# A change to a kernel

A Trainium2 kernel in raw Bass. Each change is traced through the code before it is run; then its result is given, and at the end why.

## The inputs

From the reference program:

~~~python
D_MODEL = 2048
BATCH = 1
SEQ = 256
DEPTH = 1
HEAD_DIM = 128
HEADS = 4
GROUP_W = HEADS * HEAD_DIM
D_MIX = 4 * GROUP_W
N_SOFTMAX_HEADS = 2 * HEADS
MLSTM_CHUNK = 64
MLSTM_CONV = 4
MOBA_BLOCK = 256
MOBA_TOPK = 3
MOBA_QC = 16
RET_CHUNK = 128
NSA_CMP_LEN = 32
NSA_CMP_STRIDE = 16
NSA_SEL_BLOCK = 64
NSA_SEL_TOPN = 4
NSA_WINDOW = 512
NSA_QC = 32
WIN_QBLOCK = 128
N_GROUPS = 4
EXPERTS_PER_GROUP = 8
N_EXPERTS = N_GROUPS * EXPERTS_PER_GROUP
TOP_K_IN_GROUP = 2
D_EXPERT = 512
MOE_BLOCK = 128
NORM_EPS = 1e-6
NEG = -1e30
BIG = 1e9
D_IN = sum(w for _, w in IN_LAYOUT)
kernel_name = 'hybrid_mlstm_moba_retnet_nsa_hmoe'
_drawn_inputs = setup_inputs
def setup_inputs(seed: int = 0) -> dict:
    key = jax.random.key(seed)
    keys = iter(jax.random.split(key, 40))
    def nrm(shape, scale):
        return jax.random.normal(next(keys), shape, jnp.float32) * scale
    L, D, H, DH = DEPTH, D_MODEL, HEADS, HEAD_DIM
    f_bias = jnp.linspace(3.0, 6.0, H, dtype=jnp.float32)[None, :] + nrm((L, H), 0.1)
    return {
        'x': nrm((BATCH, SEQ, D), 1.0),
        'c': nrm((BATCH, D), 1.0),
        'norm1_g': 1.0 + nrm((L, D), 0.02),
        'norm2_g': 1.0 + nrm((L, D), 0.02),
        'ada_w': nrm((L, D, 6 * D), 0.5 * D ** -0.5),
        'ada_b': nrm((L, 6 * D), 0.01),
        'w_in': nrm((L, D, D_IN), D ** -0.5),
        'mlstm_gate_b': jnp.stack([nrm((L, H), 0.1), f_bias], axis=1),
        'mlstm_conv_w': nrm((L, MLSTM_CONV, 2 * GROUP_W), MLSTM_CONV ** -0.5),
        'mlstm_out_g': 1.0 + nrm((L, DH), 0.02),
        'moba_qk_g': 1.0 + nrm((L, 2, DH), 0.02),
        'ret_out_g': 1.0 + nrm((L, DH), 0.02),
        'nsa_q_g': 1.0 + nrm((L, DH), 0.02),
        'nsa_k_g': 1.0 + nrm((L, 3, DH), 0.02),
        'nsa_cmp_pos': nrm((L, 2, NSA_CMP_LEN, DH), 0.02),
        'nsa_cmp_w1': nrm((L, 2, NSA_CMP_LEN * DH, DH), (NSA_CMP_LEN * DH) ** -0.5),
        'nsa_cmp_w2': nrm((L, 2, DH, DH), DH ** -0.5),
        'w_out': nrm((L, D_MIX, D), D_MIX ** -0.5),
        'router_g_w': nrm((L, D, N_GROUPS), D ** -0.5),
        'router_g_b': nrm((L, N_GROUPS), 0.01),
        'router_e_w': nrm((L, D, N_EXPERTS), D ** -0.5),
        'router_e_b': nrm((L, N_EXPERTS), 0.01),
        'exp_w1': nrm((L, N_EXPERTS, D, D_EXPERT), D ** -0.5),
        'exp_w3': nrm((L, N_EXPERTS, D, D_EXPERT), D ** -0.5),
        'exp_w2': nrm((L, N_EXPERTS, D_EXPERT, D), D_EXPERT ** -0.5),
    }
def setup_inputs(seed=0):
    import zlib
    import numpy as np
    out = dict(_drawn_inputs(seed))
    spreads = {}
    factors = {'norm1_g': 7.024,
     'norm2_g': 5.386,
     'ada_b': 5.35,
     'mlstm_out_g': 8.0,
     'moba_qk_g': 8.0,
     'ret_out_g': 8.0,
     'nsa_q_g': 8.0,
     'nsa_k_g': 8.0,
     'nsa_cmp_pos': 8.0,
     'router_g_b': 8.0,
     'router_e_b': 8.0}
    for name, (base, spread) in spreads.items():
        noise = np.random.default_rng([zlib.crc32(name.encode()), seed]).standard_normal(out[name].shape)
        drawn = base * np.exp(spread * noise) if base else spread * noise
        out[name] = jnp.asarray(drawn.astype(out[name].dtype))
    for name, factor in factors.items():
        out[name] = (out[name] * factor).astype(out[name].dtype)
    return out
~~~

## The kernel

This version passes the check below. Parts that the changes do not touch are left out, as marked.

~~~python
from contextlib import ExitStack
import numpy as np
import concourse.bass as bass
from concourse import mybir
F32 = mybir.dt.float32
I32 = mybir.dt.int32
ALU = mybir.AluOpType
ACT = mybir.ActivationFunctionType
AX = mybir.AxisListType.X
P = 128
D = 2048
T = 256
TT = T // P
KT = D // P
# ... lines 15 to 17 left out
NE = 32
NG = 4
EPG = NE // NG
# ... lines 21 to 47 left out
ADA = ADA_FIRST + ADA_LATER
# ... lines 49 to 79 left out
STREAM = ([('ada', n) for n in range(len(ADA_FIRST))]
          + [(s if s != 'cmp_hid' else 'cmp', a) for s, a in ORDER if s in ('chunk', 'ada', 'cmp_hid')]
          + [('wout', n) for n in range(D // 512)])
RING = 4
HALF = 8 * 512
PER_GROUP = 24
EXPERT_BASE = 2 * len(STREAM)
SEMAPHORES = (
# ... lines 88 to 95 left out
    "hid_ready", "cmp_projected", "kc_normed", "turned_ready", "kc_turned", "kct_ready", "cmp_scores_done",
    "cmp_exp", "cmp_p_turned", "cmp_pT_ready", "cmp_pv_done", "normed", "kc_read", "vc_ready",
    "cmp_scores_read", "scores_read", "m_o_read", "yT_ready_m", "turned", "cmp_y", "o_read", "exp_done",
    "p_turned", "pT_ready", "o_done", "gate_rows_ready", "hsel_ready", "m_cols_turned", "conv_done",
# ... lines 100 to 106 stand in the diff
    "group_arg", "group_exp", "pair_arg", "pair_exp", "e_ready", "dve_step", "hid_read", "r_o_read",
    "dve_loop_step",
)
def constants():
# ... lines 111 to 115 left out
    put('ident', np.eye(P))
# ... lines 117 to 119 left out
    put('iota', np.tile(np.arange(32), (P, 1)))
# ... lines 121 to 134 left out
def build_program(nc, a, out):
    with ExitStack() as ctx:
# ... lines 137 to 140 left out
        ring = [sb(f"ring{s}", HALF) for s in range(RING)]
# ... lines 142 to 146 left out
        Z = sb("Z", 10 * 1024)
        pad = sb("pad", 2 * H * (T + 3))
        tmp = sb("tmp", 2048)
# ... lines 150 to 162 left out
        modc = sb("modc", 4 * KT)
        gsc = sb("gsc", 2 * KT)
# ... lines 165 to 174 left out
        W = psum("W", 2048)
        M = psum("M", 1536)
# ... lines 177 to 179 left out
        xs = buf_x[:].rearrange("p (a d) -> p a d", a=TT)
        YT = buf_x[:].rearrange("p (k t) -> p k t", k=KT)
        negmask = Z[:, 5120:5376]
        def const(name):
            o, w = CONST[name]
            return consts[:, o:o + w]
        ident, tri, ones, sel4 = const('ident'), const('tri'), const('ones'), const('sel4')
# ... lines 187 to 202 left out
        GAIN = {'m': CA_G, 'b_q': CA_G + 1, 'b_k': CA_G + 2, 'r': CA_G + 3, 'n_q': CA_G + 4,
                'cmp': CA_G + 5, 'n_ks': CA_G + 6, 'n_kw': CA_G + 7}
        used = [0]
        def sm(n):
            o = used[0]
            used[0] += n
            assert used[0] <= 512
            return small[:, o:o + n]
        minus_half = sm(8)
        ss, rst = sm(8), sm(8)
        ssx, rsx = sm(2), sm(2)
        mx, nmx, lsum, fac = sm(8), sm(8), sm(8), sm(8)
        ssy, rsy = sm(8), sm(8)
        bcol_enm, den = sm(16), sm(8)
        bcol, enm = bcol_enm[:, 0:8], bcol_enm[:, 8:16]
        ssc, rsc = sm(1), sm(1)
        cmx, csum, cf = sm(8), sm(8), sm(8)
# ... lines 220 to 227 stand in the diff
        half_used = sem["half_used"]
        def chunk_no(name):
            return CHUNKS.index(name) + 1
        def item_done(eng, kind, arg):
            eng.wait_ge(half_used, 2 * (STREAM.index((kind, arg)) + 1))
# ... lines 233 to 236 left out
        h2T = Z[:, 0:4096].rearrange("p (k t) -> p k t", k=KT)
        yacc = Z[:, 0:4096].rearrange("p (a d) -> p a d", a=TT)
        XT = Z[:, 4096:6144].rearrange("p (k j) -> p k j", k=KT)
        ysb = Z[:, 6144:8192]
        Gm = tmp[:, 0:256].rearrange("p (a q j) -> p a q j", a=TT, q=4)
        Gg = tmp[:, 256:512].rearrange("p (a q j) -> p a q j", a=TT, q=4)
        GT = tmp[:, 512:768]
        hh, ee, aa = (tmp[:, 768 + 128 * i:896 + 128 * i] for i in range(3))
# ... lines 245 to 256 left out
        def _(sp):
            for i in range(EXPERT_BASE):
                kind, arg = STREAM[i // 2]
                hf = i % 2
                if i >= RING:
                    sp.wait_ge(half_used, i - RING + 1)
                dst = ring[i % RING][:].rearrange("p (k n) -> p k n", k=8)
                ks = slice(8 * hf, 8 * hf + 8)
# ... lines 265 to 268 left out
                elif kind == 'cmp':
                    src = cmp1[hf].rearrange("(l p) e -> p l e", p=P)
                    dst = ring[i % RING][:].rearrange("p (l e) -> p l e", l=CMP_LEN)
# ... lines 272 to 294 stand in the diff
        @block.gpsimd
        def _(pool):
            pool.memset(minus_half, -0.5).then_inc(sem["exponent_ready"], 1)
# ... lines 298 to 303 left out
            for step, arg in ORDER:
# ... lines 305 to 313 left out
                elif step == 'scores':
# ... lines 315 to 319 left out
                    elif arg == 'win':
                        pool.wait_ge(sem["scores_done"], n_att)
                        o, w = CONST['decay']
                        pool.dma_start(Z[:, 3072:4096], a['consts'][:, o:o + w]).then_inc(sem["decay_loaded"], 16)
                elif step == 'r_scores':
                    pool.wait_ge(sem["r_scores_done"], 1)
                    wrv = wr.rearrange("p (k n) -> p k n", k=KT)
                    pool.dma_start(wrv[:, :, 0:NG], kview(a['router_g_w'][0])).then_inc(sem["router_loaded"], 16)
                    pool.dma_start(wrv[:, :, NG:36], kview(a['router_e_w'][0])).then_inc(sem["router_loaded"], 16)
                    pool.dma_start(rb[:, 0:NG], a['router_g_b'].to_broadcast([P,
                            NG])).then_inc(sem["router_loaded"], 16)
                    pool.dma_start(rb[:, NG:36], a['router_e_b'].to_broadcast([P,
                            NE])).then_inc(sem["router_loaded"], 16)
                elif (step, arg) == ('chunk', CHUNKS[-1]):
                    item_done(pool, 'chunk', arg)
# ... lines 335 to 340 stand in the diff
            def half_arrives():
                i = half[0]
                pe.wait_ge(slot_full[i % RING], 16 * (i // RING + 1))
                return ring[i % RING]
            def half_done(ins):
                ins.then_inc(half_used, 1)
# ... lines 347 to 350 left out
            pe.transpose(M[:, 0:88], r3[0:88, 0, :], ident[0:88, 0:88])
            pe.transpose(M[:, 512:608], r3[0:96, 1, :], ident[0:96, 0:96])
            pe.transpose(M[:, 1024:1088], r3[0:64, 2, :], ident[0:64, 0:64]).then_inc(sem["cols_turned"], 1)
# ... lines 354 to 625 left out
            for tt in range(TT):
                for k in range(KT):
                    ins = pe.matmul(M[:, tt * 512:tt * 512 + 36], h2T[:, k, tt * P:tt * P + P], wr[:, 36 * k:36 * k + 36],
                                    start=(k == 0), stop=(k == KT - 1))
            ins.then_inc(sem["router_done"], 1)
            pe.wait_ge(sem["mask_ready"], 1)
            pe.matmul(M[:, 0:NE], tri, mask[:, 0:NE], start=True, stop=True)
            pe.matmul(M[:, 512:512 + NE], ones, mask[:, 0:NE], start=True, stop=False)
            pe.matmul(M[:, 512:512 + NE], tri, mask[:, NE:2 * NE], start=False, stop=True)
# ... lines 635 to 659 stand in the diff
                                i = EXPERT_BASE + j
                                pe.wait_ge(slot_full[i % RING], 96 * it + 16 * (i // RING + 1))
                                w = ring[i % RING]
                                for k in range(8):
                                    kk = 8 * hf + k
                                    for c in range(4):
                                        ins = pe.matmul(M[32 * c:32 * c + 32, 512 * w13:512 * w13 + 128],
                                                        XT[:, kk, 32 * q:32 * q + 32],
                                                        w[:, 512 * k + 128 * c:512 * k + 128 * c + 128],
# ... lines 669 to 680 stand in the diff
                            w = ring[i % RING]
                            for c2 in range(2):
                                c = 2 * hf + c2
                                for m in range(4):
                                    ins = pe.matmul(A[32 * m:32 * m + 32, :], hTs[:, 32 * c:32 * c + 32],
# ... lines 686 to 699 stand in the diff
            act.dma_start(consts[:], a['consts'][:, 0:N_EARLY]).then_inc(sem["consts_loaded"], 16)
            r3 = rows.rearrange("p (i d) -> p i d", i=3)
            act.dma_start(r3[0:16, 0, :], a['c'].rearrange("o (k p) -> (o k) p",
# ... lines 703 to 718 left out
            act.dma_start(xs, x0).then_inc(sem["x_loaded"], 16)
# ... lines 720 to 729 left out
            act.dma_start(g1b[:], a['ada_b'][0:1, 2 * D:3 * D].to_broadcast([P, D])).then_inc(sem["misc_loaded"], 16)
            act.dma_start(g2b[:], a['ada_b'][0:1, 5 * D:6 * D].to_broadcast([P, D])).then_inc(sem["misc_loaded"], 16)
# ... lines 732 to 734 left out
            act.activation(cols_c[:], M[:, 1024:1088], ACT.Copy).then_inc(sem["cols_ready"], 1)
            act.wait_ge(sem["cols_ready"], 1)
            act.activation(cs[:, 0:16], cols_a[:, CA_C:CA_C + 16], ACT.Tanh, scale=0.5).then_inc(sem["c_tanh"], 1)
# ... lines 738 to 741 left out
            for b in range(4):
                act.wait_ge(sem["xT_turned1"], b + 1)
                act.activation(buf_h[:, b * 1024:(b + 1) * 1024], W[:, (b % 2) * 1024:(b % 2) * 1024 + 1024],
                               ACT.Copy).then_inc(sem["xT_copied1"], 1)
            def ada_evacuate(n):
                item_done(act, 'ada', n)
                act.activation(ada_s[:], A[:], ACT.Copy).then_inc(sem["ada_partial"], 1)
# ... lines 749 to 752 left out
            for step, arg in ORDER:
                if step == 'ada':
                    ada_evacuate(arg)
                elif step == 'chunk':
# ... lines 757 to 780 left out
                    if arg in ('m_o', 'r_g'):
                        act.wait_ge(sem["chunk_copied"], n_chunk)
                        if arg == 'm_o':
                            act.activation(zslot[arg], zslot[arg], ACT.Tanh,
                                    scale=0.5).then_inc(sem["gate_tanh_m"], 1)
                        else:
                            act.wait_ge(sem["p_turned"], 3)
                            act.activation(PA[:, 0:1024], zslot[arg], ACT.Tanh,
                                    scale=0.5).then_inc(sem["gate_tanh_r"], 1)
# ... lines 790 to 799 left out
                elif step == 'cmp_hid':
                    act.wait_ge(sem["gelu_arg"], 1)
                    act.activation(tmp[:, 0:120], tmp[:, 0:120], ACT.Tanh,
                            scale=0.7978845608028654).then_inc(sem["gelu_tanh"], 1)
                elif step == 'cmp_out':
                    act.wait_ge(sem["cmp_projected"], 1)
                    act.activation(vc[0:N_CMP], M[0:N_CMP, 512:1024], ACT.Copy).then_inc(sem["vc_ready"], 1)
# ... lines 807 to 813 left out
                elif step == 'cmp_pT':
                    act.wait_ge(sem["cmp_p_turned"], 1)
                    act.activation(PB[0:N_CMP, 0:1024], M[0:N_CMP, 0:1024], ACT.Copy).then_inc(sem["cmp_pT_ready"], 1)
                elif step == 'turn':
                    n_turn += 1
                    act.wait_ge(sem["turned"], n_turn)
                    act.activation(tslot[arg], M[:, 0:1024], ACT.Copy,
                                   scale=cols_a[:, GAIN[arg]:GAIN[arg] + 1]).then_inc(sem["turned_ready"], 1)
                elif step == 'scores':
                    n_att += 1
                    act.wait_ge(sem["nmax_ready"], n_att)
                    for h in range(H):
                        act.activation(PA[:, h * T:h * T + T], PA[:, h * T:h * T + T], ACT.Exp,
                                       bias=nmx[:, 4 + h:5 + h], accum_out=lsum[:, 4 + h:5 + h])
                        o = 1024 + h * P
                        ins = act.activation(PA[:, o:o + P], PA[:, o:o + P], ACT.Exp,
                                             bias=nmx[:, h:h + 1], accum_out=lsum[:, h:h + 1])
                    ins.then_inc(sem["exp_done"], 1)
                elif step == 'turn_p':
                    act.wait_ge(sem["p_turned"], n_att)
                    act.activation(PB[:], M[:], ACT.Copy).then_inc(sem["pT_ready"], 1)
                elif step == 'conv':
                    w = int(arg == 'm_k')
                    act.wait_ge(sem["conv_sum"], w + 1)
                    act.activation(tmp[:, 1024:2048], tslot[arg], ACT.Tanh, scale=0.5).then_inc(sem["conv_tanh"], 1)
# ... lines 839 to 851 left out
            act.activation(Z[:, 6144:8192], x1[:, 1, :], ACT.Square, accum_out=ssx[:,
                    1:2]).then_inc(sem["x1_squared"], 1)
            for b in range(4):
                act.wait_ge(sem["xT_turned2"], b + 1)
                for k in range(4):
                    kk = 4 * b + k
                    ins = act.activation(h2T[:, kk, :], W[:, (b % 2) * 1024 + k * T:(b % 2) * 1024 + k * T + T],
                                         ACT.Identity, scale=gsc[:, KT + kk:KT + kk + 1],
                                         bias=modc[:, 3 * KT + kk:3 * KT + kk + 1])
                ins.then_inc(sem["xT_copied2"], 1)
            act.wait_ge(sem["group_arg"], 1)
# ... lines 863 to 885 stand in the diff
                                                 A[32 * m:32 * m + 32, :], ACT.Copy)
                        ins.then_inc(sem["y_copied"], 1)
        @block.vector
        def _(dve):
            chain = [0]
            def step_no():
                chain[0] += 1
                return chain[0]
            def tt_op(o, x, y, op):
                return dve.tensor_tensor(o, x, y, op)
            def mean_eps(dst, src, n):
                return dve.tensor_scalar(dst, src, 1.0 / n, EPS, ALU.mult, ALU.add)
            def half_one_plus(v):
                dve.tensor_scalar(v, v, 0.5, 0.5, ALU.mult, ALU.add).then_inc(sem["dve_step"], 1)
                dve.wait_ge(sem["dve_step"], step_no())
# ... lines 901 to 905 left out
            tt_op(cs[:, 16:32], cs[:, 0:16], cols_a[:, CA_C:CA_C + 16], ALU.mult).then_inc(sem["dve_step"], 1)
            dve.wait_ge(sem["dve_step"], step_no())
# ... lines 908 to 917 left out
            dve.tensor_scalar(xs[:, 1, :], xs[:, 1, :], rsx[:, 1:2], None, ALU.mult).then_inc(sem["xhat_ready1"], 1)
            def ada_finish(n):
                part, c = ADA[n] // 4, ADA[n] % 4
                dve.wait_ge(sem["ada_summed"], n + 1)
                if part in (2, 5):
                    gv = (g1b if part == 2 else g2b)[:, 512 * c:512 * c + 512]
                    dve.wait_ge(sem["misc_loaded"], 16 * 7)
                    tt_op(gv, A[:], gv, ALU.add).then_inc(sem["ada_combined"], 1)
                    return
                o = {1: 0, 0: KT, 4: 2 * KT, 3: 3 * KT}[part] + 4 * c
                tt_op(modc[:, o:o + 4], A[:, 0:4], cols_b[:,
                        16 * part + 4 * c:16 * part + 4 * c + 4], ALU.add).then_inc(sem["ada_combined"], 1)
                if part in (0, 3):
                    sub = int(part == 3)
                    dve.wait_ge(sem["ada_combined"], n + 1)
                    dve.scalar_tensor_tensor(gsc[:, KT * sub + 4 * c:KT * sub + 4 * c + 4],
                                             modc[:, 2 * KT * sub + 4 * c:2 * KT * sub + 4 * c + 4], 1.0,
                                             cols_a[:, CA_N1 + 16 * sub + 4 * c:CA_N1 + 16 * sub + 4 * c + 4],
                                             ALU.add, ALU.mult).then_inc(sem["dve_step"], 1)
                    dve.wait_ge(sem["dve_step"], step_no())
# ... lines 938 to 945 left out
            def out_norm(who, hs):
                tt_op(tmp[:, 0:1024], hs, hs, ALU.mult).then_inc(sem["dve_step"], 1)
                dve.wait_ge(sem["dve_step"], step_no())
                dve.tensor_reduce(ssy, tth(tmp[:, 0:1024]), AX, ALU.add).then_inc(sem["dve_step"], 1)
                dve.wait_ge(sem["dve_step"], step_no())
# ... lines 951 to 956 left out
                    dve.wait_ge(sem["dve_step"], step_no())
                dve.wait_ge(sem[f"y_{who}_rstd"], 1)
                tt_op(tth(hs), tth(hs), bc(rsy, DH), ALU.mult).then_inc(sem["dve_step"], 1)
                dve.wait_ge(sem["dve_step"], step_no())
# ... lines 961 to 975 left out
                    dve.memset(zeros, 0.0).then_inc(sem["dve_step"], 1)
                    dve.wait_ge(sem["dve_step"], step_no())
# ... lines 978 to 982 left out
                    dve.tensor_scalar(sgn[:], exc, 0.5, 0.5, ALU.mult, ALU.add).then_inc(sem["dve_step"], 1)
                    dve.wait_ge(sem["dve_step"], step_no())
# ... lines 985 to 987 left out
                    dve.scalar_tensor_tensor(fa, fp, 0.0, fa, ALU.min, ALU.subtract).then_inc(sem["dve_step"], 1)
                    dve.wait_ge(sem["dve_step"], step_no())
                    dve.tensor_tensor_scan(fp, fa, zeros, 0.0, ALU.add, ALU.add).then_inc(sem["dve_step"], 1)
                    dve.wait_ge(sem["dve_step"], step_no())
                    b_row = gat[0:H, 0:T]
                    tt_op(b_row, ip, fp, ALU.subtract).then_inc(sem["dve_step"], 1)
                    dve.wait_ge(sem["dve_step"], step_no())
                    dve.tensor_tensor_scan(fa, b_row, b_row, 0.0, ALU.max, ALU.max).then_inc(sem["dve_step"], 1)
                    dve.wait_ge(sem["dve_step"], step_no())
                    dve.scalar_tensor_tensor(gat[0:H, T:2 * T], fa, -1.0, fp, ALU.mult,
                            ALU.subtract).then_inc(sem["dve_step"], 1)
                    dve.wait_ge(sem["dve_step"], step_no())
# ... lines 1000 to 1018 left out
                    tt_op(v, hid[:], hid[:], ALU.mult).then_inc(sem["dve_step"], 1)
                    dve.wait_ge(sem["dve_step"], step_no())
                    dve.tensor_scalar(v, v, 0.044715, 1.0, ALU.mult, ALU.add).then_inc(sem["dve_step"], 1)
                    dve.wait_ge(sem["dve_step"], step_no())
# ... lines 1023 to 1031 left out
                    tt_op(sq, kc, kc, ALU.mult).then_inc(sem["dve_step"], 1)
                    dve.wait_ge(sem["dve_step"], step_no())
                    dve.tensor_reduce(ssc[0:60, :], sq, AX, ALU.add).then_inc(sem["dve_step"], 1)
                    dve.wait_ge(sem["dve_step"], step_no())
# ... lines 1036 to 1044 left out
                    dve.tensor_reduce(cmx, s3, AX, ALU.max).then_inc(sem["dve_step"], 1)
                    dve.wait_ge(sem["dve_step"], step_no())
# ... lines 1047 to 1050 left out
                    dve.tensor_reduce(csum, s3, AX, ALU.add).then_inc(sem["dve_step"], 1)
                    dve.wait_ge(sem["dve_step"], step_no())
                    dve.tensor_scalar(csum, csum, 1e-30, None, ALU.max).then_inc(sem["dve_step"], 1)
                    dve.wait_ge(sem["dve_step"], step_no())
                    dve.reciprocal(cf, csum).then_inc(sem["dve_step"], 1)
                    dve.wait_ge(sem["dve_step"], step_no())
                    cf2 = cf.rearrange("p (a h) -> p a h", a=TT)
                    tt_op(cf2, cf2, sgv[:, :, 0:H], ALU.mult).then_inc(sem["dve_step"], 1)
                    dve.wait_ge(sem["dve_step"], step_no())
# ... lines 1060 to 1065 left out
                    tt_op(tmp[:, 0:1024], z, z, ALU.mult).then_inc(sem["dve_step"], 1)
                    dve.wait_ge(sem["dve_step"], step_no())
                    dve.tensor_reduce(ss, tth(tmp[:, 0:1024]), AX, ALU.add).then_inc(sem["dve_step"], 1)
                    dve.wait_ge(sem["dve_step"], step_no())
# ... lines 1070 to 1076 left out
                    tt_op(heads(PA[:, 0:1024]), heads(M[:, 0:1024]), al, ALU.add).then_inc(sem["dve_step"], 1)
                    dve.wait_ge(sem["dve_step"], step_no())
                    tt_op(heads(PA[:, 1024:1536]), heads(M[:, 1024:1536]), al[:, :, P:T],
                            ALU.add).then_inc(sem["scores_read"], 1)
                    dve.tensor_reduce(mx[:, 4:8], heads(PA[:, 0:1024]), AX, ALU.max).then_inc(sem["dve_step"], 1)
                    dve.wait_ge(sem["dve_step"], step_no())
                    dve.wait_ge(sem["scores_read"], n_att)
                    dve.tensor_reduce(mx[:, 0:4], heads(PA[:, 1024:1536]), AX, ALU.max).then_inc(sem["dve_step"], 1)
                    dve.wait_ge(sem["dve_step"], step_no())
# ... lines 1086 to 1088 left out
                    dve.reciprocal(fac, lsum).then_inc(sem["dve_step"], 1)
                    dve.wait_ge(sem["dve_step"], step_no())
# ... lines 1091 to 1093 left out
                        tt_op(f2, f2, sgv[:, :, br * H:br * H + H], ALU.mult).then_inc(sem["dve_step"], 1)
                        dve.wait_ge(sem["dve_step"], step_no())
# ... lines 1096 to 1108 left out
                            ins.then_inc(sem["dve_step"], 1)
                            dve.wait_ge(sem["dve_step"], step_no())
# ... lines 1111 to 1116 left out
                                0.0).then_inc(sem["dve_step"], 1)
                        dve.wait_ge(sem["dve_step"], step_no())
# ... lines 1119 to 1129 left out
                                ins.then_inc(sem["dve_step"], 1)
                                dve.wait_ge(sem["dve_step"], step_no())
# ... lines 1132 to 1157 left out
                    dve.tensor_copy(den, M[:, 1024:1032]).then_inc(sem["dve_step"], 1)
                    dve.wait_ge(sem["dve_step"], step_no())
                    dve.scalar_tensor_tensor(den, den, -1.0, den, ALU.mult, ALU.max).then_inc(sem["dve_step"], 1)
                    dve.wait_ge(sem["dve_step"], step_no())
                    tt_op(den, den, enm, ALU.max).then_inc(sem["dve_step"], 1)
                    dve.wait_ge(sem["dve_step"], step_no())
# ... lines 1164 to 1182 left out
            for n in range(D // 512):
# ... lines 1184 to 1193 left out
                tt_op(xo, xo, t3, ALU.add).then_inc(sem["x1_ready"], 1)
# ... lines 1195 to 1198 left out
            dve.tensor_scalar(xs[:, 1, :], x1[:, 1, :], rsx[:, 1:2], None, ALU.mult).then_inc(sem["xhat_ready2"], 1)
# ... lines 1200 to 1203 left out
            dve.wait_ge(sem["router_done"], 1)
            tt_op(L, M[:, 0:1024].rearrange("p (a n) -> p a n", a=TT)[:, :, 0:36],
                  rb[:].unsqueeze(1).to_broadcast([P, TT, 36]), ALU.add).then_inc(sem["dve_step"], 1)
            dve.wait_ge(sem["dve_step"], step_no())
            def first_maximum(dst, vals, top, n):
# ... lines 1209 to 1211 left out
                tt_op(dst, vals, bc(top, n), ALU.is_equal).then_inc(sem["dve_step"], 1)
# ... lines 1213 to 1218 left out
                tt_op(dst, t, bc(rt[:, 38:40], n), ALU.is_equal).then_inc(sem["dve_step"], 1)
# ... lines 1220 to 1223 left out
            tt_op(eg, Lg, bc(rt[:, 0:2], NG), ALU.subtract).then_inc(sem["group_arg"], 1)
            mp = mprod.rearrange("p (a g j) -> p a g j", a=TT, g=NG)
            ogb = og.unsqueeze(3).to_broadcast([P, TT, NG, EPG])
            tt_op(mp, Le, ogb, ALU.mult).then_inc(sem["dve_step"], 1)
            dve.wait_ge(sem["dve_step"], step_no())
            lev = le_g[:, 0:16].rearrange("p (a j) -> p a j", a=TT)
            dve.tensor_reduce(lev, mp.rearrange("p a g j -> p a j g"), AX, ALU.add).then_inc(sem["dve_step"], 1)
# ... lines 1231 to 1233 left out
            dve.scalar_tensor_tensor(l2, o1, NEG, lev, ALU.mult, ALU.add).then_inc(sem["dve_step"], 1)
# ... lines 1235 to 1238 left out
            dve.tensor_reduce(rt[:, 16:18], eg, AX, ALU.add).then_inc(sem["dve_step"], 1)
# ... lines 1240 to 1243 left out
            dve.tensor_scalar(rt[:, 26:28], rt[:, 24:26], 1.0, None, ALU.add).then_inc(sem["dve_step"], 1)
# ... lines 1245 to 1252 left out
            tt_op(lev, o1, bc(rt[:, 30:32], EPG), ALU.mult).then_inc(sem["dve_step"], 1)
            dve.wait_ge(sem["dve_step"], step_no())
            tt_op(l2, o2, bc(rt[:, 32:34], EPG), ALU.mult).then_inc(sem["dve_step"], 1)
            dve.wait_ge(sem["dve_step"], step_no())
            tt_op(lev, lev, l2, ALU.add).then_inc(sem["dve_step"], 1)
            dve.wait_ge(sem["dve_step"], step_no())
# ... lines 1259 to 1286 stand in the diff
                    it = 8 * r + g
                    count = [0]
# ... lines 1289 to 1316 stand in the diff
                tt_op(yacc[:, tt, :], yacc[:, tt, :], x1[:, tt, :], ALU.add).then_inc(sem["out_ready"], 1)
INPUTS = ('x', 'c', 'norm1_g', 'norm2_g', 'ada_w', 'ada_b', 'w_in', 'mlstm_gate_b', 'mlstm_conv_w', 'mlstm_out_g',
          'moba_qk_g', 'ret_out_g', 'nsa_q_g', 'nsa_k_g', 'nsa_cmp_pos', 'nsa_cmp_w1', 'nsa_cmp_w2', 'w_out',
          'router_g_w', 'router_g_b', 'router_e_w', 'router_e_b', 'exp_w1', 'exp_w3', 'exp_w2')
# ... lines 1321 to 1330 left out
~~~

## The check

Each version is built for the chip and then run in the instruction-level simulator with its race detector on. The run must end, and the outputs must be finite and agree with the reference within bounds. A version can fail by a data race, a semaphore race, a deadlock, NaN or inf, wrong values, a read of memory that it has not written, or a refusal by the build. The simulator fills memory that was never written with NaN and refuses most reads of bytes that still belong to an earlier tile.

## Change 1, to the kernel above

~~~diff
--- before.py
+++ after.py
@@ -100,7 +100,7 @@
     "yT_ready_n", "y_ready_b", "m_scores_done", "m_p_ready", "r_p_ready", "yT_ready_b", "m_pv_done",
     "r_pv_done", "y_ready_n", "y_ready_m", "y_ready_r", "m_cols_read", "m_args_ready", "y_turned_n",
     "y_turned_m", "y_turned_b", "y_turned_r", "yT_ready_r", "x1_ready", "router_done", "mask_ready",
-    "places_done", "g_ready", "y_added", "gathered", "g_turned", "xt_act", "xt_dve", "gt_ready", "hh_ready",
+    "places_done", "g_ready", "y_added", "gathered", "g_turned", "xt_act", "xt_dve", "gt_ready", "round_shifted", "hh_ready",
     "hh_turned", "hT_ready", "y_copied", "scattered", "x_loaded", "c_tanh", "x_squared", "gains_ready",
     "gate_tanh_m", "gate_tanh_r", "n_gate_tanh", "f_abs", "f_exp", "f_one", "f_ln", "gelu_arg", "gelu_tanh",
     "cmp_arg", "cmp_e", "nmax_ready", "conv_sum", "conv_tanh", "enm_ready", "m_decay_ready", "x1_squared",
@@ -220,8 +220,8 @@
         cs = sm(48)
         exc = sm(24)
         lg = sm(TT * 36)
-        pos = sm(TT * NE)
-        gate = sm(TT * NE)
+        pos = sm(TT * (NE + 4))
+        gate = sm(TT * (NE + 4))
         rt = sm(40)
         sem = {name: ctx.enter_context(nc.semaphore(name)) for name in SEMAPHORES}
         slot_full = [sem[f"slot_full{s}"] for s in range(RING)]
@@ -272,23 +272,27 @@
                 else:
                     src = w_out[:, ks, 512 * arg:512 * arg + 512]
                 sp.dma_start(dst, src).then_inc(slot_full[i % RING], 16)
+            def four_experts(r, g):
+                for j in range(PER_GROUP):
+                    q, part, hf = j // 6, j % 6 // 2, j % 2
+                    i = EXPERT_BASE + j
+                    sp.wait_ge(half_used, PER_GROUP * 8 * r + PER_GROUP * g + (i - RING + 1))
+                    if part < 2:
+                        w = a['exp_w1' if part == 0 else 'exp_w3'][0]
+                        sp.dma_start(ring[i % RING][:].rearrange("p (k n) -> p k n", k=8),
+                                     w[4 * g + q].rearrange("(k p) n -> p k n", p=P)[:, 8 * hf:8 * hf + 8, :]
+                                     ).then_inc(slot_full[i % RING], 16)
+                    else:
+                        w = a['exp_w2'][0]
+                        sp.dma_start(ring[i % RING][:].rearrange("p (c n) -> p c n", c=2),
+                                     w[4 * g + q].rearrange("(c p) n -> p c n", p=P)[:, 2 * hf:2 * hf + 2, :]
+                                     ).then_inc(slot_full[i % RING], 16)
+            with sp.Fori(0, NE // 4) as g:
+                four_experts(0, g)
             rounds = load_rounds(sp)
-            with sp.Fori(0, rounds) as r:
+            with sp.Fori(1, rounds) as r:
                 with sp.Fori(0, NE // 4) as g:
-                    for j in range(PER_GROUP):
-                        q, part, hf = j // 6, j % 6 // 2, j % 2
-                        i = EXPERT_BASE + j
-                        sp.wait_ge(half_used, PER_GROUP * 8 * r + PER_GROUP * g + (i - RING + 1))
-                        if part < 2:
-                            w = a['exp_w1' if part == 0 else 'exp_w3'][0]
-                            sp.dma_start(ring[i % RING][:].rearrange("p (k n) -> p k n", k=8),
-                                         w[4 * g + q].rearrange("(k p) n -> p k n", p=P)[:, 8 * hf:8 * hf + 8, :]
-                                         ).then_inc(slot_full[i % RING], 16)
-                        else:
-                            w = a['exp_w2'][0]
-                            sp.dma_start(ring[i % RING][:].rearrange("p (c n) -> p c n", c=2),
-                                         w[4 * g + q].rearrange("(c p) n -> p c n", p=P)[:, 2 * hf:2 * hf + 2, :]
-                                         ).then_inc(slot_full[i % RING], 16)
+                    four_experts(r, g)
             sp.wait_ge(sem["out_ready"], 2)
             sp.dma_start(out[0].rearrange("(a p) d -> p a d", p=P), yacc).then_inc(sem["stored"], 16)
             sp.wait_ge(sem["stored"], 16)
@@ -335,6 +339,13 @@
                     pool.dma_start(x1, a['x'][0].rearrange("(a p) d -> p a d", p=P)).then_inc(sem["x_again"], 16)
             pool.wait_ge(sem["x1_ms"], 1)
             rsqrt(rsx).then_inc(sem["x1_rstd"], 1)
+            pool.memset(GT, 0.0).then_inc(sem["gt_ready"], 1)
+            pool.wait_ge(sem["gt_ready"], 1)
+            for q in range(4):
+                pool.memset(ysb[32 * q:32 * q + 32, :], 0.0).then_inc(sem["y_copied"], 1)
+                pool.wait_ge(sem["y_copied"], q + 1)
+            pool.wait_ge(sem["router_done"], 1)
+            pool.memset(Z[:, 0:4096], 0.0).then_inc(sem["y_added"], 1)
         @block.tensor
         def _(pe):
             half = [0]
@@ -635,25 +646,36 @@
             pe.matmul(M[:, 1024:1024 + NE], ones, mask[:, 0:NE], start=True, stop=False)
             pe.matmul(M[:, 1024:1024 + NE], ones, mask[:, NE:2 * NE], start=False,
                     stop=True).then_inc(sem["places_done"], 1)
+            def gather():
+                for b in range(2):
+                    for k in range(8 * b, 8 * b + 8):
+                        for tt in range(TT):
+                            ins = pe.matmul(W[:, k * P:k * P + P], xs[:, tt, k * P:k * P + P],
+                                            tmp[:, 128 * tt:128 * tt + 128], start=(tt == 0), stop=(tt == 1))
+                    ins.then_inc(sem["gathered"], 1)
+            def scatter(n):
+                pe.wait_ge(sem["gt_ready"], n + 1)
+                pe.wait_ge(sem["y_copied"], 4 * n + 4)
+                for tt in range(TT):
+                    pe.wait_ge(sem["y_added"], 2 * n + tt + 1)
+                    for b in range(4):
+                        ins = pe.matmul(W[:, 512 * b:512 * b + 512], GT[:, tt * P:tt * P + P],
+                                        ysb[:, 512 * b:512 * b + 512], start=True, stop=True)
+                    ins.then_inc(sem["scattered"], 1)
+            pe.wait_ge(sem["g_ready"], 1)
+            gather()
             rounds = load_rounds(pe)
             with pe.Fori(0, rounds) as r:
                 with pe.Fori(0, NE // 4) as g:
                     it = 8 * r + g
-                    pe.wait_ge(sem["g_ready"], it + 1)
-                    pe.wait_ge(sem["y_added"], 2 * it + 1)
-                    for b in range(2):
-                        for k in range(8 * b, 8 * b + 8):
-                            for tt in range(TT):
-                                ins = pe.matmul(W[:, k * P:k * P + P], xs[:, tt, k * P:k * P + P],
-                                                tmp[:, 128 * tt:128 * tt + 128], start=(tt == 0), stop=(tt == 1))
-                        ins.then_inc(sem["gathered"], 1)
-                    for tt in range(TT):
-                        ins = pe.transpose(M[:, 1024 + tt * P:1024 + tt * P + P],
-                                           tmp[:, 256 + 128 * tt:384 + 128 * tt], ident)
-                    ins.then_inc(sem["g_turned"], 1)
-                    pe.wait_ge(sem["xt_act"], it + 1)
-                    pe.wait_ge(sem["xt_dve"], it + 1)
                     for q in range(4):
+                        if q == 0:
+                            pe.wait_ge(sem["xt_act"], it + 1)
+                            pe.wait_ge(sem["xt_dve"], it + 1)
+                        elif q == 3:
+                            pe.wait_ge(sem["g_ready"], it + 2)
+                            pe.wait_ge(sem["y_added"], 2 * it + 3)
+                            gather()
                         for w13 in range(2):
                             for hf in range(2):
                                 j = 6 * q + 2 * w13 + hf
@@ -669,12 +691,16 @@
                                                         start=(kk == 0), stop=(kk == KT - 1))
                                 ins.then_inc(half_used, 1)
                         if q == 0:
-                            pe.wait_ge(sem["gt_ready"], it + 1)
+                            scatter(it)
+                            for tt in range(TT):
+                                ins = pe.transpose(M[:, 1024 + tt * P:1024 + tt * P + P],
+                                                   tmp[:, 256 + 128 * tt:384 + 128 * tt], ident)
+                            ins.then_inc(sem["g_turned"], 1)
+                            pe.wait_ge(sem["gt_ready"], it + 2)
                         pe.wait_ge(sem["hh_ready"], 4 * it + q + 1)
                         pe.transpose(M[:, 1024:1152], hh, ident).then_inc(sem["hh_turned"], 1)
                         pe.wait_ge(sem["hT_ready"], 4 * it + q + 1)
-                        if q > 0:
-                            pe.wait_ge(sem["y_copied"], 4 * it + q)
+                        pe.wait_ge(sem["y_copied"], 4 * it + q + 4)
                         for hf in range(2):
                             i = EXPERT_BASE + 6 * q + 4 + hf
                             pe.wait_ge(slot_full[i % RING], 96 * it + 16 * (i // RING + 1))
@@ -686,14 +712,7 @@
                                                     w[:, 2048 * c2 + 512 * m:2048 * c2 + 512 * m + 512],
                                                     start=(c == 0), stop=(c == 3))
                             ins.then_inc(half_used, 1)
-                    pe.wait_ge(sem["y_copied"], 4 * it + 4)
-                    for tt in range(TT):
-                        if tt == 1:
-                            pe.wait_ge(sem["y_added"], 2 * it + 2)
-                        for n in range(4):
-                            ins = pe.matmul(W[:, 512 * n:512 * n + 512], GT[:, tt * P:tt * P + P],
-                                            ysb[:, 512 * n:512 * n + 512], start=True, stop=True)
-                        ins.then_inc(sem["scattered"], 1)
+            scatter(8 * rounds)
         @block.scalar
         def _(act):
             x0 = a['x'][0].rearrange("(a p) d -> p a d", p=P)
@@ -863,23 +882,29 @@
             act.activation(rt[:, 8:16], rt[:, 8:16], ACT.Exp).then_inc(sem["group_exp"], 1)
             act.wait_ge(sem["pair_arg"], 1)
             act.activation(rt[:, 24:26], rt[:, 24:26], ACT.Exp).then_inc(sem["pair_exp"], 1)
+            def dress_tokens():
+                for k in range(8):
+                    ins = act.activation(XT[:, k, :], W[:, k * P:k * P + P], ACT.Identity,
+                                         scale=gsc[:, KT + k:KT + k + 1],
+                                         bias=modc[:, 3 * KT + k:3 * KT + k + 1])
+                ins.then_inc(sem["xt_act"], 1)
+            act.wait_ge(sem["gathered"], 1)
+            dress_tokens()
             rounds = load_rounds(act)
             with act.Fori(0, rounds) as r:
                 with act.Fori(0, NE // 4) as g:
                     it = 8 * r + g
-                    act.wait_ge(sem["gathered"], 2 * it + 1)
-                    for k in range(8):
-                        ins = act.activation(XT[:, k, :], W[:, k * P:k * P + P], ACT.Identity,
-                                             scale=gsc[:, KT + k:KT + k + 1],
-                                             bias=modc[:, 3 * KT + k:3 * KT + k + 1])
-                    ins.then_inc(sem["xt_act"], 1)
-                    act.wait_ge(sem["g_turned"], it + 1)
-                    act.activation(GT, M[:, 1024:1280], ACT.Copy).then_inc(sem["gt_ready"], 1)
                     for q in range(4):
+                        if q == 0:
+                            act.wait_ge(sem["g_turned"], it + 1)
+                            act.activation(GT, M[:, 1024:1280], ACT.Copy).then_inc(sem["gt_ready"], 1)
                         act.wait_ge(half_used, PER_GROUP * it + (EXPERT_BASE + 6 * q + 4))
                         act.activation(ee, M[:, 0:128], ACT.Tanh, scale=0.5).then_inc(sem["e_ready"], 1)
                         act.wait_ge(sem["hh_turned"], 4 * it + q + 1)
                         act.activation(hTs, M[:, 1024:1152], ACT.Copy).then_inc(sem["hT_ready"], 1)
+                        if q == 3:
+                            act.wait_ge(sem["gathered"], 2 * it + 3)
+                            dress_tokens()
                         act.wait_ge(half_used, PER_GROUP * it + (EXPERT_BASE + 6 * q + 6))
                         for m in range(4):
                             ins = act.activation(ysb[32 * q:32 * q + 32, 512 * m:512 * m + 512],
@@ -1259,28 +1284,46 @@
             tt_op(both, o1, o2, ALU.add).then_inc(sem["dve_step"], 1)
             dve.wait_ge(sem["dve_step"], step_no())
             shp = [P, TT, NG, EPG]
-            tt_op(gate.rearrange("p (a g j) -> p a g j", a=TT, g=NG), ogb, lev.unsqueeze(2).to_broadcast(shp),
+            pos3 = pos.rearrange("p (a n) -> p a n", a=TT)
+            gate3 = gate.rearrange("p (a n) -> p a n", a=TT)
+            tt_op(gate3[:, :, 0:NE].rearrange("p a (g j) -> p a g j", g=NG), ogb, lev.unsqueeze(2).to_broadcast(shp),
                   ALU.mult).then_inc(sem["dve_step"], 1)
             dve.wait_ge(sem["dve_step"], step_no())
             tt_op(mask.rearrange("p (a g j) -> p a g j", a=TT, g=NG), ogb, both.unsqueeze(2).to_broadcast(shp),
                   ALU.mult).then_inc(sem["mask_ready"], 1)
             dve.wait_ge(sem["places_done"], 1)
-            tt_op(pos.rearrange("p (a n) -> p a n", a=TT),
-                  M[:, 0:1024].rearrange("p (a n) -> p a n", a=TT)[:, :, 0:NE],
+            tt_op(pos3[:, :, 0:NE], M[:, 0:1024].rearrange("p (a n) -> p a n", a=TT)[:, :, 0:NE],
                   mask.rearrange("p (a n) -> p a n", a=TT), ALU.mult).then_inc(sem["dve_step"], 1)
             dve.wait_ge(sem["dve_step"], step_no())
-            dve.tensor_scalar(pos, pos, -1.0, None, ALU.add).then_inc(sem["dve_step"], 1)
-            dve.wait_ge(sem["dve_step"], step_no())
+            dve.tensor_scalar(pos3[:, :, NE:NE + 4], pos3[:, :, 0:4], -33.0, None, ALU.add)
+            dve.tensor_copy(gate3[:, :, NE:NE + 4], gate3[:, :, 0:4]).then_inc(sem["dve_step"], 1)
+            dve.wait_ge(sem["dve_step"], step_no())
+            dve.tensor_scalar(pos3[:, :, 0:NE], pos3[:, :, 0:NE], -1.0, None, ALU.add).then_inc(sem["dve_step"], 1)
+            dve.wait_ge(sem["dve_step"], step_no())
+            iob = const('iota').unsqueeze(1).unsqueeze(1).to_broadcast([P, TT, 4, 32])
+            def column(v, g):
+                return v[:, :, bass.ds(4 * g, 4)].unsqueeze(3).to_broadcast([P, TT, 4, 32])
+            def dress_tokens():
+                for k in range(8, KT):
+                    ins = dve.tensor_scalar(XT[:, k, :], W[:, k * P:k * P + P], gsc[:, KT + k:KT + k + 1],
+                                            modc[:, 3 * KT + k:3 * KT + k + 1], ALU.mult, ALU.add)
+                ins.then_inc(sem["xt_dve"], 1)
+            tt_op(Gm, column(pos3, 0), iob, ALU.is_equal).then_inc(sem["dve_step"], 1)
+            dve.wait_ge(sem["dve_step"], step_no())
+            tt_op(Gg, Gm, column(gate3, 0), ALU.mult).then_inc(sem["g_ready"], 1)
             dve.tensor_reduce(rt[:, 34:35], M[:, 1024:1024 + NE], AX, ALU.max).then_inc(sem["dve_step"], 1)
             dve.wait_ge(sem["dve_step"], step_no())
             dve.tensor_scalar(cnt_i[:], rt[:, 34:35], 31.0, None, ALU.add).then_inc(sem["dve_step"], 1)
             dve.wait_ge(sem["dve_step"], step_no())
             dve.tensor_scalar(cnt_i[:], cnt_i[:], 5, None, ALU.logical_shift_right).then_inc(sem["rounds_ready"], 1)
-            dve.memset(Z[:, 0:4096], 0.0).then_inc(sem["y_added"], 1)
+            dve.wait_ge(sem["gathered"], 2)
+            dress_tokens()
+            def add_scattered(n):
+                for tt in range(TT):
+                    dve.wait_ge(sem["scattered"], 2 * n + tt + 1)
+                    dve.wait_ge(sem["y_added"], 2 * n + tt + 1)
+                    tt_op(yacc[:, tt, :], W[:], yacc[:, tt, :], ALU.add).then_inc(sem["y_added"], 1)
             rounds = load_rounds(dve)
-            pos3 = pos.rearrange("p (a n) -> p a n", a=TT)
-            gate3 = gate.rearrange("p (a n) -> p a n", a=TT)
-            iob = const('iota').unsqueeze(1).unsqueeze(1).to_broadcast([P, TT, 4, 32])
             LINKS = 1 + 4
             with dve.Fori(0, rounds) as r:
                 with dve.Fori(0, NE // 4) as g:
@@ -1289,28 +1332,26 @@
                     def loop_step_no():
                         count[0] += 1
                         return LINKS * it + count[0]
-                    def column(v):
-                        return v[:, :, bass.ds(4 * g, 4)].unsqueeze(3).to_broadcast([P, TT, 4, 32])
-                    tt_op(Gm, column(pos3), iob, ALU.is_equal).then_inc(sem["dve_loop_step"], 1)
-                    dve.wait_ge(sem["dve_loop_step"], loop_step_no())
-                    tt_op(Gg, Gm, column(gate3), ALU.mult).then_inc(sem["g_ready"], 1)
-                    dve.wait_ge(sem["gathered"], 2 * it + 2)
-                    for k in range(8, KT):
-                        ins = dve.tensor_scalar(XT[:, k, :], W[:, k * P:k * P + P], gsc[:, KT + k:KT + k + 1],
-                                                modc[:, 3 * KT + k:3 * KT + k + 1], ALU.mult, ALU.add)
-                    ins.then_inc(sem["xt_dve"], 1)
                     for q in range(4):
                         dve.wait_ge(sem["e_ready"], 4 * it + q + 1)
-                        dve.scalar_tensor_tensor(aa, ee, 1.0, M[:, 0:128], ALU.add,
-                                ALU.mult).then_inc(sem["dve_loop_step"], 1)
+                        dve.scalar_tensor_tensor(aa, ee, 1.0, M[:, 0:128], ALU.add, ALU.mult).then_inc(
+                            sem["dve_loop_step"], 1)
                         dve.wait_ge(sem["dve_loop_step"], loop_step_no())
-                        dve.scalar_tensor_tensor(hh, M[:, 512:640], 0.5, aa, ALU.mult,
-                                ALU.mult).then_inc(sem["hh_ready"], 1)
-                    for tt in range(TT):
-                        dve.wait_ge(sem["scattered"], 2 * it + tt + 1)
-                        tt_op(yacc[:, tt, :], W[:], yacc[:, tt, :], ALU.add).then_inc(sem["y_added"], 1)
+                        dve.scalar_tensor_tensor(hh, M[:, 512:640], 0.5, aa, ALU.mult, ALU.mult).then_inc(
+                            sem["hh_ready"], 1)
+                        if q == 0:
+                            add_scattered(it)
+                            dve.wait_ge(sem["g_turned"], it + 1)
+                            tt_op(Gm, column(pos3, g + 1), iob, ALU.is_equal).then_inc(sem["dve_loop_step"], 1)
+                            dve.wait_ge(sem["dve_loop_step"], loop_step_no())
+                            tt_op(Gg, Gm, column(gate3, g + 1), ALU.mult).then_inc(sem["g_ready"], 1)
+                        elif q == 3:
+                            dve.wait_ge(sem["gathered"], 2 * it + 4)
+                            dress_tokens()
                     assert count[0] == LINKS
-                dve.tensor_scalar(pos, pos, -32.0, None, ALU.add)
+                dve.tensor_scalar(pos, pos, -32.0, None, ALU.add).then_inc(sem["round_shifted"], 1)
+                dve.wait_ge(sem["round_shifted"], r + 1)
+            add_scattered(8 * rounds)
             for tt in range(TT):
                 tt_op(yacc[:, tt, :], yacc[:, tt, :], g2b[:], ALU.mult).then_inc(sem["dve_step"], 1)
                 dve.wait_ge(sem["dve_step"], step_no())
~~~

### Trace

1. Hunks in order.
- Semaphore list: adds `round_shifted`.
- `pos` and `gate` grow from 64 to 72 columns each.
- SP: round 0 of the expert loads is peeled off and runs before `load_rounds`; the rest run in `Fori(1, rounds)`.
- Pool: zeroes `GT`, `ysb` and `Z[:, 0:4096]`; increments `gt_ready` by 1, `y_copied` by 4, `y_added` by 1.
- PE: `gather()` is prefetched before the loop and at q == 3; `scatter(it)` moves into q == 0 of the next trip, and the transposes of Gg follow it.
- ACT: the token dressing is prefetched; the `GT` copy stands at the head of q == 0.
- DVE: four wrap columns, a first Gm/Gg before the loop, `add_scattered(it)` inside q == 0, the next Gm/Gg after it, dressing at q == 3, and a final `add_scattered(8 * rounds)`.

2. Space in `small`. The columns are 8 + 16 + 4 + 32 + 16 + 24 + 2 + 24 = 126, then cs 48 (174), exc 24 (198), lg 72 (270), pos 72 (342), gate 72 (414), rt 40 (454). The assert allows 512.

3. SP. Half j of trip g in round 0 waits `half_used >= 24g + EXPERT_BASE + j - 3`, the old value with r = 0. Slots and counts agree with `96 * it + 16 * (i // RING + 1)` on PE. With rounds = 1 the second loop covers no trip. The values are kept.

4. Wrap columns. For group 8, columns 32:36 hold raw pos - 33, which is (pos - 1) - 32, the next round's value for experts 0 to 3. The shift by -32 covers all 72 columns, and `round_shifted` is waited on with r + 1. At g = 7 `column(pos3, g + 1)` reads 32:36, inside the 36-column row. The first `tensor_scalar` has no increment; is its later overwrite of its own source 0:4 ordered? The Trainium skill's TensorE page calls DVE strict FIFO, but its VectorE page warns that this does not cover a read after a write. Here the source is read first and written second, with a wait on the intervening `tensor_copy`. No stale read arises.

5. Pool fills. The `ysb` writes follow `x1_ms`, and `ysb` shares Z[:, 6144:8192] with ACT's Square output; the line joining `x1_squared` to `x1_ms` is left out. The `Z[:, 0:4096]` fill follows `router_done`, after the last h2T matmul. Whether mask, mprod or other scratch alias tmp[:, 512:768] or Z is in omitted lines and stays open.

6. Gather counts. `gathered` is 2 after the first gather; ACT waits 1 and DVE waits 2. Trip 0 at q == 3 adds 2, and ACT waits 3, DVE 4. Trip 5 gives 13 and 14. W before the refill: `y_added >= 2 * it + 3` needs both adds of that trip. XT at q == 3: ACT rewrites it after `half_used` reaches 24it + EXPERT_BASE + 22, so the w1/w3 matmuls of q = 3 are finished; DVE is behind `e_ready` 4it + 4, which follows the same wait. Both overwrites are closed.

7. `y_copied` counts. Pool leaves 4. `scatter(0)` needs 4, A for q = 0 needs 4, q = 1 needs 5. The last scatter with n = 8 rounds needs 4n + 4 and gets exactly that.

8. Trip 0, q = 0, on each engine. PE: `xt_act` and `xt_dve` are 1, so the w1 and w3 matmuls run and `half_used` reaches EXPERT_BASE + 4. Then `scatter(0)`: `gt_ready >= 1` and `y_copied >= 4` are met by Pool. For tt = 0, `y_added >= 1` is met, four matmuls run and `scattered` becomes 1. For tt = 1, `pe.wait_ge(sem["y_added"], 2 * n + tt + 1)` asks for 2.

9. Who raises `y_added` from 1 to 2? The old DVE memset with its increment is removed; Pool's fill supplied the 1. The only other printed increment is in `add_scattered`, the tt = 0 add, whose own waits, `scattered >= 1` and `y_added >= 1`, are met. Does DVE get there?

10. DVE in trip 0, q = 0 first executes `dve.wait_ge(sem["e_ready"], 4 * it + q + 1)`, value 1. Only after that wait and the aa and hh operations does it call `add_scattered(it)`. So the add needs the first `e_ready`.

11. ACT in trip 0, q = 0 first executes `act.wait_ge(sem["g_turned"], it + 1)`, value 1, then copies `GT`, and only then waits `half_used` and issues the Tanh that increments `e_ready`. So `e_ready` needs `g_turned`.

12. PE increments `g_turned` only on the transpose placed after `scatter(it)`. No printed line outside the loop increments it. PE is still inside `scatter(0)` at tt = 1, waiting for `y_added` 2. The circle is PE (`y_added` 2), DVE (`e_ready` 1), ACT (`g_turned` 1), PE. Could an engine pass a wait early? Each wait sits in its engine's own stream ahead of the needed instruction. The PE window described by the Trainium skill's TensorE page pulls only LDWEIGHTS ahead; the transposes are matmuls and stay in program order.

13. Is the loop entered? Every token picks two experts, so the largest count is above 0 and (count + 31) >> 5 is at least 1. The before version had no such circle: its transposes came straight after the gather and its scatter stood after all four q.

14. Remaining places. PSUM: gather halves fill W banks 0-1 and 2-3, read by ACT and DVE respectively after their increments. M[:, 1024:1280] is rewritten by the transposes after `hT_ready` of the previous trip, and the hh transpose waits `gt_ready` it + 2. These orders hold but are not reached past the stall.

15. Weighing. The circle closes on the first trip on every schedule, with all values read from printed lines. Only hidden aliases behind Pool's early fills could produce an earlier race, and nothing printed shows one. The forecast is that PE, ACT and DVE stop in the first group, with SP waiting on `half_used` behind them: a deadlock.

Verdict before the run: it deadlocks (chance of passing: 3 in 100).

### Result

The version deadlocked.

~~~text
DeadlockException: Deadlock detected!
simulate(): machine quiescent with 27 timeline(s) still parked — deadlock:
  Core 0: PE waits for DVE, DVE waits for ACT, ACT waits for PE.
  The program has branches, so an instruction said to be still to come may never run.
  Core 0: PE is stuck at I-2870 (Matmult, kernel.py:662): y_added (Sem209) is 1 and must be >= 2. DVE I-4366 (TensorTensor, kernel.py:920) would add 1, but comes 5 instructions after I-4353, where DVE is stuck; 3 more instructions would 
~~~

## Trying a fix

Steps 8 to 12 found this circle: PE stuck at `y_added` 1 of 2, DVE before its add, ACT short of `g_turned`; the message is cut. ACT's Tanh needs no `GT`, so it goes first. Separately, the last `scatter` lacks waits on `xt_act` and `xt_dve`.

~~~diff
--- before.py
+++ after.py
@@ -713,4 +713,6 @@
                                                     start=(c == 0), stop=(c == 3))
                             ins.then_inc(half_used, 1)
+            pe.wait_ge(sem["xt_act"], 8 * rounds + 1)
+            pe.wait_ge(sem["xt_dve"], 8 * rounds + 1)
             scatter(8 * rounds)
         @block.scalar
@@ -896,9 +898,9 @@
                     it = 8 * r + g
                     for q in range(4):
+                        act.wait_ge(half_used, PER_GROUP * it + (EXPERT_BASE + 6 * q + 4))
+                        act.activation(ee, M[:, 0:128], ACT.Tanh, scale=0.5).then_inc(sem["e_ready"], 1)
                         if q == 0:
                             act.wait_ge(sem["g_turned"], it + 1)
                             act.activation(GT, M[:, 1024:1280], ACT.Copy).then_inc(sem["gt_ready"], 1)
-                        act.wait_ge(half_used, PER_GROUP * it + (EXPERT_BASE + 6 * q + 4))
-                        act.activation(ee, M[:, 0:128], ACT.Tanh, scale=0.5).then_inc(sem["e_ready"], 1)
                         act.wait_ge(sem["hh_turned"], 4 * it + q + 1)
                         act.activation(hTs, M[:, 1024:1152], ACT.Copy).then_inc(sem["hT_ready"], 1)
~~~

`half_used` already stands at the Tanh's count before `scatter(it)`, so `e_ready`, both adds, `g_turned` and `gt_ready` follow in turn. PE still waits `gt_ready` before the hh transpose overwrites M. The two dressing counts end at 8 * rounds + 1, so the last scatter cannot write W under DVE's reads. No space or count changes. The remaining risk is an alias in left-out lines under Pool's early fills; passing is likely. Chance of passing: 80 in 100.

The patched version deadlocked.

~~~text
DeadlockException: Deadlock detected!
simulate(): machine quiescent with 5 timeline(s) still parked — deadlock:
  The program has branches, so an instruction said to be still to come may never run.
  Core 0: SP is stuck at I-436 (DMACopy, kernel.py:287): half_used (Sem104) is 286 and must be >= 287. Everything found on this core that adds to it has run; PE I-3420 (Matmult, kernel.py:711) is the last in program order.
  Core 0: PE is stuck at I-4469 (EventSemaphore, just after kernel.py:662): barrier_Pool_Activation_PE_DVE_SP_release (Sem97) is 0 and must be >= 1. PL I-4476 (EventSemaphore) would add 4, but comes 1 instruction after I-4475, where PL is stuck.
[cut]
~~~

### A second try, on top of the first

The first circle is gone; a fault it hid now shows, and the message is cut. PE has finished, at the closing barrier; SP still waits for `half_used` 287 of 286. Round 0 never asks for more than EXPERT_BASE + 188, while each round adds 192. As 286 is below 384, PE ran one round, so EXPERT_BASE is 94. SP's 287 is 192 + 94 + 4 - 3: round 1, group 0, j = 4. The body of `Fori(1, rounds)` thus ran with rounds equal to 1, against step 3. One repair is a loop that is never empty. Halves j = 0 to 3 go before `load_rounds`; each trip loads its rest and the next group's first four. As with `gather()`, the last prefetch goes unused; SP awaits its completion.

~~~diff
--- before.py
+++ after.py
@@ -273,6 +273,6 @@
                     src = w_out[:, ks, 512 * arg:512 * arg + 512]
                 sp.dma_start(dst, src).then_inc(slot_full[i % RING], 16)
-            def four_experts(r, g):
-                for j in range(PER_GROUP):
+            def four_experts(r, g, halves):
+                for j in halves:
                     q, part, hf = j // 6, j % 6 // 2, j % 2
                     i = EXPERT_BASE + j
@@ -288,10 +288,16 @@
                                      w[4 * g + q].rearrange("(c p) n -> p c n", p=P)[:, 2 * hf:2 * hf + 2, :]
                                      ).then_inc(slot_full[i % RING], 16)
-            with sp.Fori(0, NE // 4) as g:
-                four_experts(0, g)
+            first, rest = range(RING), range(RING, PER_GROUP)
+            four_experts(0, 0, first)
             rounds = load_rounds(sp)
-            with sp.Fori(1, rounds) as r:
-                with sp.Fori(0, NE // 4) as g:
-                    four_experts(r, g)
+            with sp.Fori(0, rounds) as r:
+                with sp.Fori(0, NE // 4 - 1) as g:
+                    four_experts(r, g, rest)
+                    four_experts(r, g + 1, first)
+                four_experts(r, NE // 4 - 1, rest)
+                four_experts(r + 1, 0, first)
+            for j in first:
+                i = EXPERT_BASE + j
+                sp.wait_ge(slot_full[i % RING], 96 * 8 * rounds + 16 * (i // RING + 1))
             sp.wait_ge(sem["out_ready"], 2)
             sp.dma_start(out[0].rearrange("(a p) d -> p a d", p=P), yacc).then_inc(sem["stored"], 16)
~~~

Every SP loop now has at least one trip. The last prefetch asks at most for 192 * rounds + EXPERT_BASE, exactly PE's final `half_used`, so SP ends. The order of loads, slots and counts is kept; the largest group index is 7, and the four closing waits match those loads. New risks are the expression `r + 1` in a wait and the four extra transfers. PE reached its end before, so wrong values remain the main unknown; passing is likely. Chance of passing: 86 in 100.

The patched version passed the check.

The run confirms the patched version in the simulator; it was not run on a chip. It cures both deadlocks; the second was no circle, since SP waited for an increment that no engine had left to make. What it gives up is round 0 ahead of `load_rounds`: four halves remain there, all that RING holds before PE frees one. Four transfers at the end go unused. The last `scatter`'s `xt_act` wait is spare, since `y_copied` follows ACT's dressing. No run tested its `xt_dve` wait alone. The body of `load_rounds` is left out, so that SP reads the same count as PE is inferred: a larger count on SP would have hung the patched version too.

## Why change 1 failed

The rule that decides the first deadlock comes from the code: each engine's stream is in order, and every needed increment stands behind a blocked wait. The Trainium skill's TensorE page lets only LDWEIGHTS be pulled ahead, and ACT and DVE are strict FIFO. A chip would hang too (not run).

The second deadlock lay in SP's peel. By the second run, a `Fori` whose start equals its end, with that end loaded at run time as `rounds` is here, still executes its body once. SP therefore began a round of loads that PE never consumed, and the first half beyond the four ring slots waited for an increment that nobody makes. Before the change the loop was `Fori(0, rounds)`, and step 13 shows that rounds is at least 1, so the case could not occur.

The trace in hindsight. The verdict was right, and steps 8 to 12 decided it. Step 3 is wrong where it says "With rounds = 1 the second loop covers no trip": the second run shows that the body ran, a second deadlock that the first one hid.

Step 14 is incomplete: among the remaining PSUM accesses it leaves out one overwrite of W. After the last trip's `gather()`, `scatter(8 * rounds)` overwrites W, but its `y_added` wait of 16 * rounds + 1 is already met by the add at q == 0. No wait there covers DVE's last `dress_tokens()` read of W columns 1024 to 2047. That is a likely data race in the failing version (not run without the added wait); the patched version waits on `xt_dve` there.

Step 5 rested on left-out lines for aliases of GT and Z. The patched version keeps those fills and passed, so the check found no race in them.

To carry over. When an instruction that waits is moved ahead of increments in its own engine's stream, follow each of its waits through all that the other engines wait for before they make the awaited increment. Then check a copy peeled off a loop for the buffer waits that the loop copy had in front of it. When a first round is peeled off a `Fori`, do not assume that the remaining `Fori` skips its body when its start equals its end.
